# A change to a kernel

A Trainium2 kernel in Tile for eight cores. Each change is traced through the code before it is run; then its result is given, and at the end why.

## The inputs

From the reference program:

~~~python
D_MODEL = 2048
BATCH = 1
SEQ = 256
DEPTH = 1
MLSTM_WIDTH = D_MODEL // 2
MLSTM_HEADS = 4
MLSTM_V_DIM = MLSTM_WIDTH // MLSTM_HEADS
MLSTM_QK_DIM = MLSTM_V_DIM // 2
MLSTM_CHUNK = 64
CONV_WIDTH = 4
S5_WIDTH = D_MODEL - MLSTM_WIDTH
S5_GROUP = 16
S5_GROUPS = S5_WIDTH // S5_GROUP
S5_STATE = 64
DT_MIN = 1e-3
DT_MAX = 1e-1
D_MIX = MLSTM_WIDTH + S5_WIDTH
QK_COLS = 2 * MLSTM_HEADS * MLSTM_QK_DIM
V_COLS = MLSTM_HEADS * MLSTM_V_DIM
O_COLS = MLSTM_WIDTH
GATE_COLS = MLSTM_HEADS
IN_COLS = QK_COLS + V_COLS + O_COLS + 2 * GATE_COLS + S5_WIDTH
D_FF = ((8 * D_MODEL // 3 + 255) // 256) * 256
EPS = 1e-6
kernel_name = "macaron_mlstm_s5_hybrid"
~~~

The reference program's inputs, by name, type and shape, before any split over the cores:

~~~text
x: bfloat16 [1, 256, 2048]
ffn1_norm: bfloat16 [1, 2048]
ffn1_w1: bfloat16 [1, 2048, 5632]
ffn1_w3: bfloat16 [1, 2048, 5632]
ffn1_w2: bfloat16 [1, 5632, 2048]
mix_norm: bfloat16 [1, 2048]
w_in: bfloat16 [1, 2048, 4104]
conv_w: bfloat16 [1, 4, 1024]
conv_b: bfloat16 [1, 1024]
b_i: bfloat16 [1, 4]
b_f: bfloat16 [1, 4]
mlstm_norm: bfloat16 [1, 1024]
lam_re: bfloat16 [1, 64, 64]
lam_im: bfloat16 [1, 64, 64]
log_dt: bfloat16 [1, 64]
b_re: bfloat16 [1, 64, 64, 16]
b_im: bfloat16 [1, 64, 64, 16]
c_re: bfloat16 [1, 64, 16, 64]
c_im: bfloat16 [1, 64, 16, 64]
d_skip: bfloat16 [1, 64, 16]
w_glu: bfloat16 [1, 1024, 1024]
b_glu: bfloat16 [1, 1024]
w_out: bfloat16 [1, 2048, 2048]
ffn2_norm: bfloat16 [1, 2048]
ffn2_w1: bfloat16 [1, 2048, 5632]
ffn2_w3: bfloat16 [1, 2048, 5632]
ffn2_w2: bfloat16 [1, 5632, 2048]
final_norm: bfloat16 [2048]
~~~

## The kernel

This version passes the check below. Parts that the changes do not touch are left out, as marked.

~~~python
from concourse import mybir
import concourse.bass as bass
from concourse.masks import make_identity, make_upper_triangular
BF = mybir.dt.bfloat16
F32 = mybir.dt.float32
FP16 = mybir.dt.float16
G8 = [list(range(8))]
A8 = ("core_a", "core_b", "hbm")
H4 = ("core_a", "core_b")
ALU = mybir.AluOpType
AF = mybir.ActivationFunctionType
EPS = 1e-6
MAGIC = 12582912.0
DBG = False
def input_shard_spec():
    return {
        "ffn1_w1": (None, None, A8), "ffn1_w3": (None, None, A8), "ffn1_w2": (None, A8, None),
        "ffn2_w1": (None, None, A8), "ffn2_w3": (None, None, A8), "ffn2_w2": (None, A8, None),
        "b_i": (None, H4), "b_f": (None, H4), "mlstm_norm": (None, A8),
        "lam_re": (None, A8, None), "lam_im": (None, A8, None), "log_dt": (None, A8),
        "b_re": (None, A8, None, None), "b_im": (None, A8, None, None),
        "c_re": (None, A8, None, None), "c_im": (None, A8, None, None),
        "d_skip": (None, A8, None), "w_glu": (None, None, A8), "b_glu": (None, A8),
    }
def kernel(tc, ins, outs):
    nc = tc.nc
    out = outs[0]
    V, S, T, GP, SY = nc.vector, nc.scalar, nc.tensor, nc.gpsimd, nc.sync
    def dbg(name, ap, dt):
        if DBG:
            d = nc.dram_tensor("dbg_" + name, list(ap.shape), dt, kind="Internal")
            SY.dma_start(out=d.ap(), in_=ap)
    with tc.sbuf_pool(name="sb", bufs=1) as sb, tc.psum_pool(name="ps", bufs=1) as pp, \
            tc.manual_schedule(engines={mybir.EngineType.PE, mybir.EngineType.Activation, mybir.EngineType.DVE}):
        cnt = [0]
        def bank(i, shape, dt=F32):
            cnt[0] += 1
            return pp.tile(shape, dt, name=f"bk{i}_{cnt[0]}", tag=f"b{i}")
        def tl(name, shape, dt=F32, **kw):
            return sb.tile(shape, dt, name=name, **kw)
        def warm(n, b):
            pw_ = bank(b, [128, 512])
            for _ in range(n):
                T.matmul(pw_[:, 0:128], lhsT=onesb[:], rhs=onesb[:], start=True, stop=True)
        dep = mybir.DependencyInfo(mybir.DependencyClass.Sync, mybir.DependencyReason.DATA)
        chain = []
        def bulk(out_, in_, window=3, after=None):
            d = SY.dma_start(out=out_, in_=in_)
            if after is not None:
                tc.add_manual_dep(d.ins, after.ins.name, dep, reason="bulk load gate")
            if window and len(chain) >= window:
                tc.add_manual_dep(d.ins, chain[-window].ins.name, dep, reason="bulk load window")
            chain.append(d)
# ... lines 54 to 90 left out
        def dyn_small():
            SY.dma_start(out=xown, in_=ins["x"][0][bass.ds(pid * 32, 32), :])
            cw, cb = ins["conv_w"][0], ins["conv_b"][:, :]
            for i in range(2):
                SY.dma_start(out=prow[4 * i:4 + 4 * i, :], in_=cw[:, bass.ds(hd * 128 + 512 * i, 128)])
                SY.dma_start(out=prow[8 + i:9 + i, :], in_=cb[:, bass.ds(hd * 128 + 512 * i, 128)])
        def load_ffn(n, win, after=None, chunks=(0, 1, 2, 3)):
# ... lines 98 to 109 left out
        def load_w2(n):
            w2d = ins[n + "_w2"][0]
            w2 = []
            for c in range(4):
                w = tl(f"w2_{n}{c}", [128, 6, 512], BF, tag=f"w2_{c}")
                cs = slice(512 * c, 512 * c + 512)
                bulk(w[:, 0:5, :], w2d[0:640, cs].rearrange("(o p) c -> p o c", p=128))
                GP.memset(w[64:128, 5, :].bitcast(F32), 0.0)
                bulk(w[0:64, 5, :], w2d[640:704, cs])
                w2.append(w)
            return w2
# ... lines 121 to 125 left out
        onesf = tl("onesf", [128, 128])
        V.memset(onesf[:], 1.0)
        idh = tl("idh", [128, 128], FP16)
        V.tensor_copy(out=idh[:], in_=idb[:])
        idf = tl("idf", [128, 128])
        V.tensor_copy(out=idf[:], in_=idb[:])
# ... lines 132 to 159 left out
        qkp = tl("qkp", [128, 2, 259], BF)
        GP.memset(qkp[:, :, 0:3], 0.0)
        vsb = tl("vsb", [128, 2, 258], BF)
# ... lines 163 to 188 left out
        V.tensor_copy(out=colv[:, 0:64], in_=pcol[:])
        res0 = tl("res0", [128, 16, 32], tag="x0")
        cbh = tl("cbh", [128, 3])
        def late_columns():
            pcol2 = bank(7, [128, 12], BF)
            T.transpose(pcol2[:], prow[:], idb[0:12, 0:12])
            V.tensor_copy(out=colv[:, 64:76], in_=pcol2[:])
            V.tensor_scalar(out=cbh[:], in0=colv[:, 72:75], scalar1=0.5, scalar2=None, op0=ALU.mult)
            pr = bank(6, [128, 16, 32], BF)
            for o in range(16):
                T.transpose(pr[:, o, :], xown[:, o * 128:(o + 1) * 128], idb[0:32, 0:32])
            V.tensor_copy(out=res0[:], in_=pr[:])
# ... lines 201 to 228 left out
        wglu = tl("wglu", [128, 8, 128], BF)
        bulk(wglu[:], ins["w_glu"][0].rearrange("(o p) c -> p o c", p=128))
        state = {}
        gbf = tl("gbf", [128, 2])
        gnh = tl("gnh", [128, 128])
        def precompute_vec():
# ... lines 235 to 271 left out
            L = tl("L", [128, 2, 4, 5])
# ... lines 273 to 303 left out
            V.tensor_mul(out=w[:, 0], in0=a_[:], in1=lr)
            V.tensor_mul(out=t1[:], in0=b_, in1=li)
            V.tensor_add(out=w[:, 0], in0=w[:, 0], in1=t1[:])
            V.tensor_mul(out=w[:, 1], in0=b_, in1=lr)
            V.tensor_mul(out=t1[:], in0=a_[:], in1=li)
            V.tensor_sub(out=w[:, 1], in0=w[:, 1], in1=t1[:])
            for i in range(2):
                V.tensor_mul(out=w[:, i], in0=w[:, i], in1=dn[:])
            W = tl("W", [128, 2, 4, 4])
            t3 = tl("t3", [128, 4, 4])
            wb = [w[:, i].unsqueeze(2).broadcast_to([128, 4, 4]) for i in range(2)]
            V.tensor_mul(out=W[:, 0], in0=wb[0], in1=L[:, 0, :, 0:4])
            V.tensor_mul(out=t3[:], in0=wb[1], in1=L[:, 1, :, 0:4])
            V.tensor_sub(out=W[:, 0], in0=W[:, 0], in1=t3[:])
            V.tensor_mul(out=W[:, 1], in0=wb[0], in1=L[:, 1, :, 0:4])
            V.tensor_mul(out=t3[:], in0=wb[1], in1=L[:, 0, :, 0:4])
            V.tensor_add(out=W[:, 1], in0=W[:, 1], in1=t3[:])
            bf = tl("bf", [128, 2, 4, 16])
            V.tensor_copy(out=bf[:], in_=bn[:])
            Wb = [W[:, i].rearrange("p j e -> p e j").unsqueeze(3).broadcast_to([128, 4, 4, 16]) for i in range(2)]
            bb = [bf[:, i].unsqueeze(1).broadcast_to([128, 4, 4, 16]) for i in range(2)]
            q1 = tl("q1", [128, 576], tag="t2")[:, 0:256].rearrange("p (a b c) -> p a b c", a=4, b=4, c=16)
            q2 = tl("q2", [128, 576], tag="t3")[:, 0:256].rearrange("p (a b c) -> p a b c", a=4, b=4, c=16)
            for ri, (x0, y0, x1, y1, op) in enumerate(((0, 0, 1, 1, ALU.subtract), (0, 1, 1, 0, ALU.add))):
                V.tensor_mul(out=q1[:], in0=Wb[x0], in1=bb[y0])
                V.tensor_mul(out=q2[:], in0=Wb[x1], in1=bb[y1])
                for gm in range(2):
                    h_ = slice(64 * gm, 64 * gm + 64)
                    dst = Bd[h_, :, ri, :].rearrange("p e (j w) -> p e j w", w=160)[:, :, :, 16 * gm:16 * gm + 16]
                    V.tensor_tensor(out=dst, in0=q1[h_], in1=q2[h_], op=op)
            state["L"] = L
        def precompute_pe():
            L = state["L"]
# ... lines 337 to 344 left out
            V.tensor_scalar(out=c0[:, 1, :], in0=ctm[:, 1, :], scalar1=-1.0, scalar2=None, op0=ALU.mult)
            state["c0"] = c0
            g1 = tl("g1", [128, 576], tag="t0")[:, 0:512].rearrange("p (a b c) -> p a b c", a=4, b=4, c=32)
            g2 = tl("g2", [128, 576], tag="t1")[:, 0:512].rearrange("p (a b c) -> p a b c", a=4, b=4, c=32)
            Lb = [L[:, i, :, 1:5].rearrange("p j e -> p e j").unsqueeze(3).broadcast_to([128, 4, 4, 32]) for i in range(2)]
            cb_ = [ctm[:, i, :].rearrange("p (j w) -> p j w", w=32).unsqueeze(1).broadcast_to([128, 4, 4, 32]) for i in range(2)]
            dst = [Cz[:, :, i] for i in range(2)]
            V.tensor_mul(out=g1[:], in0=Lb[0], in1=cb_[0])
            GP.tensor_mul(out=g2[:], in0=Lb[1], in1=cb_[1])
            V.tensor_sub(out=dst[0], in0=g1[:], in1=g2[:])
            g3 = tl("g3", [128, 576], tag="t2")[:, 0:512].rearrange("p (a b c) -> p a b c", a=4, b=4, c=32)
            g4 = tl("g4", [128, 576], tag="t3")[:, 0:512].rearrange("p (a b c) -> p a b c", a=4, b=4, c=32)
            nL = tl("nL", [128, 4, 5])
            V.tensor_scalar(out=nL[:], in0=L[:, 1], scalar1=-1.0, scalar2=None, op0=ALU.mult)
            nLb = nL[:, :, 1:5].rearrange("p j e -> p e j").unsqueeze(3).broadcast_to([128, 4, 4, 32])
            V.tensor_mul(out=g3[:], in0=nLb, in1=cb_[0])
            GP.tensor_mul(out=g4[:], in0=Lb[0], in1=cb_[1])
            V.tensor_sub(out=dst[1], in0=g3[:], in1=g4[:])
            dgw = tl("dgw", [128, 8, 128], BF)
            for j in range(8):
                GP.tensor_scalar(out=dgw[:, j, :], in0=idb[:], scalar1=colv[:, 64 + j:65 + j], scalar2=None, op0=ALU.mult)
            state["dgw"] = dgw
        def precompute_k():
            c0 = state["c0"]
            pk = bank(4, [128, 4, 128])
            for d in range(4):
                for j in range(4):
                    for ri in range(2):
                        T.matmul(pk[:, d, 32 * j:32 * j + 32], lhsT=Bd[:, d, ri, 128 * j:128 * j + 128],
                                 rhs=c0[:, ri, 32 * j:32 * j + 32], start=ri == 0, stop=ri == 1)
            Tm = tl("Tm", [128, 4, 128], BF)
            V.scalar_tensor_tensor(out=Tm[:, 0, :], in0=idf[:], scalar=colv[:, 75:76], in1=pk[:, 0, :], op0=ALU.mult, op1=ALU.add)
            S.activation(out=Tm[:, 1:4, :], in_=pk[:, 1:4, :], func=AF.Copy)
            state["Tm"] = Tm
        def precompute_bt(es):
            if not es[0]:
                state["Bt"] = tl("Bt", [128, 4096], BF, tag="Bt")[:].rearrange("p (e r j s) -> p e r j s", e=4, r=2, j=4)
            Bt = state["Bt"]
            for e in es:
                pb = bank(5 if e % 2 == 0 else 4, [128, 2, 4, 128], BF)
                for ri in range(2):
                    for j in range(4):
                        T.transpose(pb[:, ri, j, :], Bd[:, e, ri, 128 * j:128 * j + 128], idb[:])
                (S.copy if e % 2 else V.tensor_copy)(out=Bt[:, e], in_=pb[:])
        precompute_vec()
        def ffn_w13_chunk(psf, w, c, xr):
            if c < 3:
                for kk in range(4):
                    for f in range(6):
                        mm13(psf, w, c, kk, f, xr)
            else:
                for f in (5, 0, 1, 2, 3, 4):
                    for kk in range(4):
                        mm13(psf, w, c, kk, f, xr)
        def mm13(psf, w, c, kk, f, xr):
            k = 4 * c + kk
            x_ = xr(k)
            if f < 5:
                T.matmul(psf[f][:, 0, :], lhsT=w[:, kk, 128 * f:128 * f + 128], rhs=x_, start=k == 0, stop=k == 15, skip_group_check=True)
                T.matmul(psf[f][:, 1, :], lhsT=w[:, kk, 768 + 128 * f:896 + 128 * f], rhs=x_, start=False, stop=k == 15, skip_group_check=True)
            else:
                T.matmul(psf[5][:, 0, :], lhsT=w[:, kk, 640:768], rhs=x_, start=k == 0, stop=k == 15, skip_group_check=True)
        def ffn_act(psf, rb, n):
            g = tl("g_" + n, [128, 6, 256], BF, tag="g")
            V.memset(g[64:128, 5, :], 0.0)
            pend = []
            def finish():
                if pend:
                    pt, f, s, h3 = pend.pop()
                    V.tensor_mul(out=g[pt, f, :], in0=s[pt, :], in1=h3)
            for f in (5, 0, 1, 2, 3, 4):
# ... lines 416 to 421 left out
                else:
# ... lines 423 to 426 left out
                    else:
                        V.tensor_mul(out=h, in0=psf[f][:], in1=rb[:].unsqueeze(1).broadcast_to([128, 2, 256]))
                    S.activation(out=s[pt, :], in_=h[pt, 0, :], func=AF.Silu)
                    h3 = h[pt, 1, :]
# ... lines 431 to 434 left out
        YB = ((6, 7), (0, 1), (2, 3), (4, 5))
        yst = {}
        def y_chunk(n, c, emit, scale, early=None):
            py = early[c] if early and c in early else [bank(YB[c][i], [128, 2, 256]) for i in range(2)]
            for dk in range(4):
# ... lines 440 to 447 left out
            for i in range(2):
                o_ = ys[:, :, 2 * i:2 * i + 2, :].rearrange("p s k t -> p k s t")
                i_ = py[i][:].rearrange("p k (s t) -> p k s t", t=32)
                if i == 1 and c == 3:
                    V.tensor_scalar(out=o_[:, 0], in0=i_[:, 0], scalar1=scale, scalar2=None, op0=ALU.mult)
                    S.activation(out=o_[:, 1], in_=i_[:, 1], func=AF.Copy, scale=scale)
                elif i == 0:
                    V.tensor_scalar(out=o_, in0=i_, scalar1=scale, scalar2=None, op0=ALU.mult)
                else:
                    S.activation(out=o_, in_=i_, func=AF.Copy, scale=scale)
            return ys
        rall_ = tl("rrall", [128, 4, 8, 128], BF)
# ... lines 460 to 462 left out
        class Exchange:
            def __init__(self, n, cc, sem0, res, gcol, do_ag):
                self.n, self.cc, self.sem0, self.res, self.gcol, self.do_ag = n, cc, sem0, res, gcol, do_ag
                self.rr = rrs
                self.xn = None
                self.inc = {}
                self.sq = {}
                if do_ag:
                    self.ag = ags
                    self.rall = tl(f"rall{n}", [128, 8, 32])
            def shared(self):
                return [self.rall[:]]
            def send(self, c, ys):
                self.inc[c] = self.cc.remote_dma_broadcast_einops(
                    self.rr[c], ys.rearrange("p s k t -> p s (k t)"), remote_sem=self.cc.sems[self.sem0 + c],
                    rearrange="R p S f -> S p R f")
            def reduce(self, c):
                n = self.n
                if c == 0:
                    self.xn = tl(f"xn{n}", [128, 16, 32], tag="x0" if n == "b" else "x1")
                self.cc.wait_inc(self.cc.sems[self.sem0 + c], self.inc[c], acquire=[self.rr[c]])
                psm = bank(6, [128, 4, 32])
                for r in range(8):
# ... lines 486 to 488 left out
                if self.do_ag:
                    xg = tl(f"xg{n}{c}", [128, 4, 32], BF, tag=f"xg{c}")
                    self.lastx = V.tensor_tensor(out=xg[:], in0=xn, in1=colv[:, self.gcol + 4 * c:self.gcol + 4 * c + 4].unsqueeze(2).broadcast_to([128, 4, 32]), op=ALU.mult)
                    self.inc[4 + c] = self.cc.remote_dma_broadcast_einops(
                        self.ag[c].rearrange("p s k t -> p s (k t)"), xg[:].rearrange("p k t -> p (k t)"),
                        remote_sem=self.cc.sems[self.sem0 + 4 + c], repeat="R p f -> S p R f")
                sq = tl(f"sq{n}{c}", [128, 4, 32], BF, tag=f"sq{c}")
                S.activation(out=sq[:], in_=xn, func=AF.Square)
                self.sq[c] = sq
            def ss(self, cs):
# ... lines 499 to 503 left out
                if 3 in cs:
                    n = self.n
                    lm = tl(f"lm{n}", [128, 32], tag="lm")
                    S.activation(out=lm[:], in_=self.pss[:], func=AF.Ln, scale=1.0 / 2048, bias=epsc[:])
                    self.r = tl(f"r{n}", [128, 32], tag="rown")
                    S.activation(out=self.r[:], in_=lm[:], func=AF.Exp, scale=-0.5)
                    if self.do_ag:
                        self.inc[8] = self.cc.remote_dma_broadcast_einops(
                            self.rall[:], self.r[:], remote_sem=self.cc.sems[self.sem0 + 8], repeat="R p f -> S p R f")
            def xr(self, c):
                self.cc.wait_inc(self.cc.sems[self.sem0 + 4 + c], self.inc[4 + c], acquire=[self.ag[c]])
            def rb(self):
                self.cc.wait_inc(self.cc.sems[self.sem0 + 8], self.inc[8], acquire=[self.rall[:]])
                return self.rall[:].rearrange("p r f -> p (r f)")
        yall = tl("yall", [128, 8, 256], BF)[:]
        rca = tl("rca", [128, 8, 1])
        ex1 = Exchange("a", None, 0, lambda: res0, 16, True)
        ex2 = Exchange("b", None, 10, lambda: ex1.xn, 32, True)
        ex3 = Exchange("c", None, 19, lambda: ex2.xn, 48, True)
        with tc.collective(replica_groups=G8, shared_outs=[rall_[:], agall[:], yall, rca[:]] + ex1.shared() + ex2.shared() + ex3.shared(), sems=28) as cc:
            ex1.cc = ex2.cc = ex3.cc = cc
            psf = [bank(i, [128, 2, 256]) for i in range(6)]
            for c in range(4):
# ... lines 527 to 532 left out
            def emit_w2(w2, g):
                def f_(o, c, dk):
                    for f in (5, 0, 1, 2, 3, 4):
                        T.matmul(o, lhsT=w2[c][:, f, 128 * dk:128 * dk + 128], rhs=g[:, f, :], start=f == 5, stop=f == 4)
                return f_
            def exchange_y(n, ex, emit, scale, fill=None, early=None):
                yst[n] = tl("ys" + n, [128, 4096], BF, tag="xT")
                for c in range(3):
                    ex.send(c, y_chunk(n, c, emit, scale, early))
                ex.reduce(0)
                ex.send(3, y_chunk(n, 3, emit, scale, early))
                ex.reduce(1)
                if fill:
                    fill(0)
                ex.reduce(2)
                if fill:
                    fill(1)
# ... lines 550 to 554 left out
            kg = bank(1, [128, 512])
            kk_ = kg[:, 0:256]
            pg = kg[:, 256:272].rearrange("p (t g) -> p t g", t=2)
            pv = [bank(2 + t, [128, 384]) for t in range(2)]
            state["xc"] = {}
            def xcopy(c):
                ex1.xr(c)
                xc = tl(f"xc{c}", [128, 1152], BF, tag=f"t{1 + c}")[:, 0:1024].rearrange("p (k t) -> p k t", k=4)
                state["last"] = V.tensor_copy(out=xc.rearrange("p k (s t) -> p k s t", t=32), in_=ex1.ag[c].rearrange("p s k t -> p s k t").rearrange("p s k t -> p k s t"))
                state["xc"][c] = xc
            def proj(c, what):
                xc = state["xc"][c]
                for w_ in what:
                    for kk in range(4):
                        k = 4 * c + kk
                        x_ = xc[:, kk, :]
                        if w_ == "u":
                            T.matmul(uq[:, 0, :], lhsT=wu[:, k, :], rhs=x_, start=k == 0, stop=k == 15, skip_group_check=True)
                        elif w_ == "q":
                            T.matmul(uq[:, 1, :], lhsT=wq[:, k, :], rhs=x_, start=False, stop=k == 15, skip_group_check=True)
                        elif w_ == "k":
                            T.matmul(kk_, lhsT=wk[:, k, :], rhs=x_, start=False, stop=k == 15, skip_group_check=True)
                        elif w_ == "g":
                            for t in range(2):
                                T.matmul(pg[:, t, :], lhsT=xc[:, kk, 128 * t:128 * t + 128], rhs=wvo[:, k, 384:392], start=k == 0 and t == 0, stop=k == 15,
                                         skip_group_check=True)
                        else:
                            t = int(w_)
                            T.matmul(pv[t][:], lhsT=xc[:, kk, 128 * t:128 * t + 128], rhs=wvo[:, k, 0:384], start=k == 0, stop=k == 15)
            S.preload_act_table_set("natural_log_exp_and_others")
            xcopy(0)
            proj(0, "ugq")
            ex1.reduce(3)
            proj(0, "k01")
            xcopy(1)
            precompute_k()
            ex1.ss((0, 1, 2, 3))
            proj(1, "ugqk01")
            xcopy(2)
            xcopy(3)
            w13b = load_ffn("ffn2", 3, state["last"], (0, 1))
            precompute_bt((0, 1, 2, 3))
            sm = bank(5, [128, 16])
            proj(2, "ugqk01")
            rbm = ex1.rb()
            for t in range(2):
                T.matmul(sm[:, t:t + 1], lhsT=rbm[0:1, 128 * t:128 * t + 128], rhs=onesf[0:1, 0:1], start=True, stop=True)
            rcol = tl("rcol", [128, 2])
            V.tensor_copy(out=rcol[:], in_=sm[:, 0:2])
            rcolh = tl("rcolh", [128, 2])
            V.tensor_scalar(out=rcolh[:], in0=rcol[:], scalar1=0.5, scalar2=None, op0=ALU.mult)
            proj(3, "ug")
            u_sb = tl("u_sb", [128, 4, 64], BF)
            V.tensor_tensor(out=u_sb[:], in0=uq[:, 0, :].rearrange("p (c s) -> p s c", s=4), in1=rbm.rearrange("p (c s) -> p s c", s=4), op=ALU.mult)
            gsel = tl("gsel", [128, 2, 8])
            for t in range(2):
                V.tensor_scalar(out=gsel[:, t, :], in0=pg[:, t, :], scalar1=rcol[:, t:t + 1], scalar2=None, op0=ALU.mult)
            lic = tl("lic", [128, 2])
            fc = tl("fc", [128, 2])
            V.tensor_scalar(out=fc[:], in0=gsel[:, :, bass.ds(vhd + 4, 1)].rearrange("p a b -> p (a b)"), scalar1=gbf[:, 1:2], scalar2=None, op0=ALU.add)
            na = tl("na", [128, 2])
            V.scalar_tensor_tensor(out=na[:], in0=fc[:], scalar=-1.0, in1=fc[:], op0=ALU.mult, op1=ALU.min)
            ef = tl("ef", [128, 2])
            S.activation(out=ef[:], in_=na[:], func=AF.Exp)
            l1 = tl("l1", [128, 2])
            S.activation(out=l1[:], in_=ef[:], func=AF.Ln, bias=onesf[:, 0:1])
            S.preload_act_table_set("silu_and_others")
            V.tensor_scalar(out=lic[:], in0=gsel[:, :, bass.ds(vhd, 1)].rearrange("p a b -> p (a b)"), scalar1=gbf[:, 0:1], scalar2=None, op0=ALU.add)
            proj(3, "qk")
            V.tensor_tensor(out=qkp[:, 0, 3:259], in0=uq[:, 1, :], in1=rbm, op=ALU.mult)
            lf = tl("lf", [128, 2])
            V.scalar_tensor_tensor(out=lf[:], in0=fc[:], scalar=0.0, in1=l1[:], op0=ALU.min, op1=ALU.subtract)
            V.tensor_tensor(out=qkp[:, 1, 3:259], in0=kk_, in1=rbm, op=ALU.mult)
            pe_ = bank(4, [128, 2, 4, 64])
            Bt, Tm, dgw = state["Bt"], state["Tm"], state["dgw"]
            def emit_e(ri):
                for j in range(4):
                    for s in range(4):
                        T.matmul(pe_[:, ri, j, :], lhsT=Bt[:, 3 - s, ri, j, :], rhs=u_sb[:, s, :], start=s == 0, stop=s == 3)
            emit_e(0)
            T.matmul(sm[:, 2:3], lhsT=triu[:], rhs=lf[:, 0:1], start=True, stop=True)
            T.matmul(sm[:, 3:4], lhsT=triu[:], rhs=lf[:, 1:2], start=True, stop=False)
            T.matmul(sm[:, 3:4], lhsT=onesf[:], rhs=lf[:, 0:1], start=False, stop=True)
            emit_e(1)
            Fc = tl("Fc", [128, 2])
            V.tensor_copy(out=Fc[:], in_=sm[:, 2:4])
            ac = tl("ac", [128, 2])
            V.tensor_sub(out=ac[:], in0=lic[:], in1=Fc[:])
            pa = bank(6, [1, 256])
            for t in range(2):
                T.matmul(pa[:, 128 * t:128 * t + 128], lhsT=ac[:, t:t + 1], rhs=idf[:], start=True, stop=True)
            pcv = bank(0, [128, 2, 256])
            for i in range(2):
                for j in range(4):
                    T.matmul(pcv[:, i, :], lhsT=dgw[:, 4 * i + j, :], rhs=qkp[:, i, j:j + 256], start=j == 0, stop=j == 3)
            pM = bank(1, [128, 384])
            T.matmul(pM[:, 0:128], lhsT=idb[:], rhs=cmask[:], start=True, stop=False, skip_group_check=True)
            T.matmul(pM[:, 256:384], lhsT=idb[:], rhs=cmask[:], start=False, stop=False, skip_group_check=True)
            proj(3, "0")
            sc, nsn, decay, rot = state["sc"], state["nsn"], state["decay"], state["rot"]
            cosb = sc[:, 0, :, 0:64].unsqueeze(1).broadcast_to([128, 2, 4, 64])
            sin_, nsin = sc[:, 1, :, 0:64], nsn[:]
            za = tl("za", [128, 1152], BF, tag="t0")[:, 0:512].rearrange("p (a b c) -> p a b c", a=2, b=4)
            zb = tl("zb", [128, 1152], BF, tag="t1")[:, 0:512].rearrange("p (a b c) -> p a b c", a=2, b=4)
            zz = tl("zz", [128, 1152], BF, tag="t2")[:, 0:512]
            xa = tl("xa", [128, 1152], BF, tag="t3")[:, 0:504].rearrange("p (a b c) -> p a b c", a=2, b=4)
            xb = zb.rearrange("p a b c -> p (a b c)")[:, 0:504].rearrange("p (a b c) -> p a b c", a=2, b=4)
            V.tensor_tensor(out=za[:], in0=pe_[:], in1=cosb, op=ALU.mult)
            mrow = tl("mrow", [1, 256])
            V.tensor_tensor_scan(out=mrow[:], data0=pa[:], data1=nrowc[:], initial=0.0, op0=ALU.max, op1=ALU.max)
            T.matmul(pM[:, 0:256], lhsT=onesf[0:1, :], rhs=mrow[:], start=False, stop=True, skip_group_check=True)
            T.matmul(pM[:, 256:384], lhsT=onesf[0:1, :], rhs=mrow[:, 128:256], start=False, stop=True, skip_group_check=True)
            V.tensor_tensor(out=zb[:, 0], in0=pe_[:, 1], in1=sin_, op=ALU.mult)
            V.tensor_tensor(out=zb[:, 1], in0=pe_[:, 0], in1=nsin, op=ALU.mult)
            V.tensor_add(out=za[:], in0=za[:], in1=zb[:])
            V.tensor_tensor_scan(out=zz, data0=decay[:].rearrange("p a b c -> p (a b c)"),
                                 data1=za.rearrange("p a b c -> p (a b c)"), initial=0.0, op0=ALU.mult, op1=ALU.add)
            zv = zz.rearrange("p (a b c) -> p a b c", a=2, b=4)
            qk = tl("qk", [128, 2, 256], BF)
            for i in range(2):
                S.activation(out=qk[:, i, :], in_=pcv[:, i, :], func=AF.Silu, bias=colv[:, 72 + i:73 + i])
            S.preload_act_table_set("exp_and_others")
            pS = bank(4, [128, 384])
            T.matmul(pS[:, 0:256], lhsT=qk[:, 1, 0:128], rhs=qk[:, 0, :], start=True, stop=True)
            T.matmul(pS[:, 256:384], lhsT=qk[:, 1, 128:256], rhs=qk[:, 0, 128:256], start=True, stop=True)
            for t in range(2):
                T.matmul(sm[:, 4 + t:5 + t], lhsT=mrow[:, 128 * t:128 * t + 128], rhs=onesf[0:1, 0:1], start=True, stop=True)
            py = bank(6, [128, 4, 64])
            for s in range(4):
                for s0 in range(s + 1):
                    T.matmul(py[:, s, :], lhsT=Tm[:, s - s0, :], rhs=u_sb[:, s0, :], start=s == 0 and s0 == 0, stop=False, skip_group_check=True)
            proj(3, "1")
            Dm = tl("Dm", [128, 384])
            S.activation(out=Dm[:, 0:256], in_=pM[:, 0:256], func=AF.Exp, scale=-1.0, bias=ac[:, 0:1])
            S.activation(out=Dm[:, 256:384], in_=pM[:, 256:384], func=AF.Exp, scale=-1.0, bias=ac[:, 1:2])
            rc = rot[:, 0].unsqueeze(1).broadcast_to([128, 2, 4, 64])[:, :, :, 0:63]
            V.tensor_tensor(out=xa[:], in0=zv[:, :, :, 0:63], in1=rc, op=ALU.mult)
            V.tensor_tensor(out=xb[:, 0], in0=zv[:, 1, :, 0:63], in1=rot[:, 2, :, 0:63], op=ALU.mult)
            V.tensor_tensor(out=xb[:, 1], in0=zv[:, 0, :, 0:63], in1=rot[:, 1, :, 0:63], op=ALU.mult)
            V.tensor_add(out=Xp[:, :, :, 1:64], in0=xa[:], in1=xb[:])
            mt = tl("mt", [128, 2])
            V.tensor_add(out=mt[:], in0=sm[:, 4:6], in1=Fc[:])
            Pm = tl("Pm", [128, 384], BF)
            V.scalar_tensor_tensor(out=Pm[:], in0=pS[:], scalar=128.0 ** -0.5, in1=Dm[:], op0=ALU.mult, op1=ALU.mult)
            em = tl("em", [128, 2])
            S.activation(out=em[:], in_=mt[:], func=AF.Exp, scale=-1.0)
            S.preload_act_table_set("gelu_apprx_tanh_and_others")
            for s in range(4):
                for ri in range(2):
                    for j in range(4):
                        T.matmul(py[32 * j:32 * j + 32, s, :], lhsT=Cz[:, s, ri, j, :], rhs=Xp[:, ri, j, :], start=False, stop=ri == 1,
                                 tile_position=(0, 32 * j), skip_group_check=True)
            ysb = tl("ysb", [128, 256], BF)
            S.activation(out=ysb[:].rearrange("p (c s) -> p s c", s=4), in_=py[:], func=AF.Gelu_apprx_tanh)
            yinc = cc.remote_dma_broadcast_einops(yall, ysb[:], remote_sem=cc.sems[9], repeat="R p f -> S p R f")
            for t in range(2):
                S.activation(out=vsb[:, t, 0:256], in_=pv[t][:, 0:256], func=AF.Copy, scale=rcol[:, t:t + 1])
            tho = tl("tho", [128, 2, 128])
            og = tl("og", [128, 2, 128])
            pN = [bank(0 + t, [128, 257]) for t in range(2)]
            T.matmul(pN[0][:], lhsT=Pm[:, 0:128], rhs=vsb[:, 0, 0:257], start=True, stop=True)
            T.matmul(pN[1][:], lhsT=Pm[:, 128:256], rhs=vsb[:, 0, 0:257], start=True, stop=False)
            T.matmul(pN[1][:], lhsT=Pm[:, 256:384], rhs=vsb[:, 1, 0:257], start=False, stop=True)
            warm(14, 7)
            ssn = tl("ssn", [128, 2])
            sqj = tl("sqj", [128, 256], BF)
            sqk = tl("sqk", [128, 256], BF)
            den = tl("den", [128, 2])
            dnm = tl("dnm", [128, 2])
            S.activation(out=sqj[:], in_=pN[0][:, 0:256], func=AF.Square, accum_out=ssn[:, 0:1])
            for t in range(2):
                V.tensor_scalar(out=dnm[:, t:t + 1], in0=pN[t][:, 256:257], scalar1=-1.0, scalar2=em[:, t:t + 1], op0=ALU.mult, op1=ALU.max)
                V.tensor_scalar(out=den[:, t:t + 1], in0=pN[t][:, 256:257], scalar1=dnm[:, t:t + 1], scalar2=None, op0=ALU.max)
            S.activation(out=sqk[:], in_=pN[1][:, 0:256], func=AF.Square, accum_out=ssn[:, 1:2])
            vv = tl("vv", [128, 2])
            V.scalar_tensor_tensor(out=vv[:], in0=den[:], scalar=EPS, in1=den[:], op0=ALU.mult, op1=ALU.mult)
            V.scalar_tensor_tensor(out=vv[:], in0=ssn[:], scalar=1.0 / 256, in1=vv[:], op0=ALU.mult, op1=ALU.add)
            fac = tl("fac", [128, 2])
            GP.tensor_tensor(out=fac[:], in0=vv[:], in1=mhalf[:], op=ALU.pow)
            for t in range(2):
                S.activation(out=tho[:, t, :], in_=pv[t][:, 256:384], func=AF.Tanh, scale=rcolh[:, t:t + 1])
            for t in range(2):
                V.scalar_tensor_tensor(out=og[:, t, :], in0=tho[:, t, :], scalar=1.0, in1=gnh[:], op0=ALU.add, op1=ALU.mult)
            yh = tl("yh", [128, 256])
            V.tensor_scalar(out=yh[:], in0=ysb[:], scalar1=0.5, scalar2=None, op0=ALU.mult)
            hm = tl("hm", [128, 2, 128], BF)
            pT = bank(5, [128, 256], BF)
            hT = tl("hT", [128, 2, 256], BF)
            for t in range(2):
                V.scalar_tensor_tensor(out=hm[:, t, :], in0=pN[t][:, bass.ds(vhalf * 128, 128)], scalar=fac[:, t:t + 1], in1=og[:, t, :], op0=ALU.mult, op1=ALU.mult)
                T.transpose(pT[:, 128 * t:128 * t + 128], hm[:, t, :], idb[:])
            V.tensor_copy(out=hT[:, 0, :], in_=pT[:])
            def emit_wo(o, c, dk, i):
                D = 4 * c + dk
                T.matmul(o, lhsT=wo[:, i, 128 * D:128 * D + 128], rhs=hT[:, i, :], start=i == 0 and dk % 2 == 0, stop=i == 1, skip_group_check=True)
            cc.wait_inc(cc.sems[9], yinc, acquire=[yall])
            pz = bank(4, [128, 256])
            for r in range(8):
                T.matmul(pz[:], lhsT=wglu[:, r, :], rhs=yall[:, r, :], start=r == 0, stop=r == 7)
            early = {}
            for c in (0, 1, 2):
                early[c] = [bank(YB[c][i], [128, 2, 256]) for i in range(2)]
                for dk in range(4):
                    emit_wo(early[c][dk // 2][:, dk % 2, :], c, dk, 0)
            tz = tl("tz", [128, 576], tag="t2")[:, 0:256]
            S.activation(out=tz[:], in_=pz[:], func=AF.Tanh, scale=0.5, bias=cbh[:, 2:3])
            V.scalar_tensor_tensor(out=hT[:, 1, :], in0=tz[:], scalar=1.0, in1=yh[:], op0=ALU.add, op1=ALU.mult)
            dbg("hT", hT[:], BF)
            dbg("xn1", ex1.xn[:], F32)
            exchange_y("b", ex2, emit_wo, 1.0, None, early)
            psf = [bank(i, [128, 2, 256]) for i in range(6)]
            for c in range(4):
                ex2.xr(c)
                ffn_w13_chunk(psf, w13b[c], c, lambda k, c=c: ex2.ag[c][:, :, k - 4 * c, :])
                if c == 0:
                    ex2.reduce(3)
                    w13b.extend(load_ffn("ffn2", 3, ex2.lastx, (2, 3)))
                    w2b = load_w2("ffn2")
                    S.preload_act_table_set("natural_log_exp_and_others")
                if c == 1:
                    ex2.ss((0, 1, 2, 3))
                    S.preload_act_table_set("silu_and_others")
            rbf = ex2.rb()
            rb2 = tl("rb2", [128, 256], tag="rb")
            V.tensor_copy(out=rb2[:], in_=rbf)
            g = ffn_act(psf, rb2, "b")
            exchange_y("c", ex3, emit_w2(w2b, g), 0.5)
            S.preload_act_table_set("natural_log_exp_and_others")
            pfin = bank(7, [128, 1])
            def ss_col(c):
                for k in range(4):
                    for a in range(4):
                        T.matmul(pfin[32 * a:32 * a + 32, :], lhsT=ex3.sq[c][:, k, :], rhs=onesb[:, 0:1], start=c == 0 and k == 0,
                                 stop=c == 3 and k == 3, tile_position=(0, 32 * a), skip_group_check=True)
            po = [bank(c, [128, 2, 4, 128], BF) for c in range(4)]
            def out_transpose(c):
                ex3.xr(c)
                for h in range(2):
                    for k in range(4):
                        for a in range(4):
                            T.transpose(po[c][32 * a:32 * a + 32, h, k, :], ex3.ag[c][:, 4 * h + a, k, :], idb[:], tile_position=(0, 32 * a))
            warm(6, 5)
            ex3.reduce(3)
            for c in range(4):
                ss_col(c)
            lmf = tl("lmf", [128, 1])
            S.activation(out=lmf[:], in_=pfin[:], func=AF.Ln, scale=1.0 / 2048, bias=epsc[:])
            rf = tl("rf", [128, 1])
            S.activation(out=rf[:], in_=lmf[:], func=AF.Exp, scale=-0.5)
            rinc = cc.remote_dma_broadcast_einops(rca[:], rf[:], remote_sem=cc.sems[27], repeat="R p f -> S p R f")
            for c in range(4):
                out_transpose(c)
            cc.wait_inc(cc.sems[27], rinc, acquire=[rca[:]])
            rsel = tl("rsel", [128, 2])
            rtmp = tl("rtmp", [128, 4])
            for h in range(2):
                V.scalar_tensor_tensor(out=rtmp[:], in0=rca[:, 4 * h:4 * h + 4, :].rearrange("p r f -> p (r f)"), scalar=1.0, in1=mask4[:],
                                       op0=ALU.mult, op1=ALU.mult, accum_out=rsel[:, h:h + 1])
            osb = tl("osb", [128, 4096], BF, tag="xT")[:].rearrange("p (h d) -> p h d", h=2)
            def out_piece(c, h, eng):
                ds = slice(512 * c, 512 * c + 512)
                if eng is V:
                    V.tensor_scalar(out=osb[:, h, ds], in0=po[c][:, h].rearrange("p a b -> p (a b)"), scalar1=rsel[:, h:h + 1], scalar2=None, op0=ALU.mult)
                else:
                    S.activation(out=osb[:, h, ds], in_=po[c][:, h].rearrange("p a b -> p (a b)"), func=AF.Copy, scale=rsel[:, h:h + 1])
            pieces = ((0, 0, V), (0, 1, S), (1, 0, V), (1, 1, V), (2, 0, S), (2, 1, V), (3, 0, V), (3, 1, S))
            for c, h, eng in pieces:
# ... lines 822 to 826 left out
~~~

## The check

Each version is built for the chip and then run in the instruction-level simulator with its race detector on. The run must end, and the outputs must be finite and agree with the reference within bounds. A version can fail by a data race, a semaphore race, a deadlock, NaN or inf, wrong values, a read of memory that it has not written, or a refusal by the build. The simulator fills memory that was never written with NaN and refuses most reads of bytes that still belong to an earlier tile. Tile gives a tile its slot at its first write; tiles of one tag take their slots in the order in which the code first writes them, while other ready work may be reordered; a deadlock over slots is found when the kernel is built.

## Change 1, to the kernel above

~~~diff
--- before.py
+++ after.py
@@ -620,11 +620,10 @@
             S.activation(out=l1[:], in_=ef[:], func=AF.Ln, bias=onesf[:, 0:1])
             S.preload_act_table_set("silu_and_others")
             V.tensor_scalar(out=lic[:], in0=gsel[:, :, bass.ds(vhd, 1)].rearrange("p a b -> p (a b)"), scalar1=gbf[:, 0:1], scalar2=None, op0=ALU.add)
-            proj(3, "qk")
+            proj(3, "q")
             V.tensor_tensor(out=qkp[:, 0, 3:259], in0=uq[:, 1, :], in1=rbm, op=ALU.mult)
             lf = tl("lf", [128, 2])
             V.scalar_tensor_tensor(out=lf[:], in0=fc[:], scalar=0.0, in1=l1[:], op0=ALU.min, op1=ALU.subtract)
-            V.tensor_tensor(out=qkp[:, 1, 3:259], in0=kk_, in1=rbm, op=ALU.mult)
             pe_ = bank(4, [128, 2, 4, 64])
             Bt, Tm, dgw = state["Bt"], state["Tm"], state["dgw"]
             def emit_e(ri):
@@ -632,14 +631,27 @@
                     for s in range(4):
                         T.matmul(pe_[:, ri, j, :], lhsT=Bt[:, 3 - s, ri, j, :], rhs=u_sb[:, s, :], start=s == 0, stop=s == 3)
             emit_e(0)
+            emit_e(1)
+            proj(3, "k")
+            V.tensor_tensor(out=qkp[:, 1, 3:259], in0=kk_, in1=rbm, op=ALU.mult)
             T.matmul(sm[:, 2:3], lhsT=triu[:], rhs=lf[:, 0:1], start=True, stop=True)
             T.matmul(sm[:, 3:4], lhsT=triu[:], rhs=lf[:, 1:2], start=True, stop=False)
             T.matmul(sm[:, 3:4], lhsT=onesf[:], rhs=lf[:, 0:1], start=False, stop=True)
-            emit_e(1)
+            sc, nsn, decay, rot = state["sc"], state["nsn"], state["decay"], state["rot"]
+            cosb = sc[:, 0, :, 0:64].unsqueeze(1).broadcast_to([128, 2, 4, 64])
+            sin_, nsin = sc[:, 1, :, 0:64], nsn[:]
+            za = tl("za", [128, 1152], BF, tag="t0")[:, 0:512].rearrange("p (a b c) -> p a b c", a=2, b=4)
+            zb = tl("zb", [128, 1152], BF, tag="t1")[:, 0:512].rearrange("p (a b c) -> p a b c", a=2, b=4)
+            zz = tl("zz", [128, 1152], BF, tag="t2")[:, 0:512]
+            xa = tl("xa", [128, 1152], BF, tag="t3")[:, 0:504].rearrange("p (a b c) -> p a b c", a=2, b=4)
+            xb = zb.rearrange("p a b c -> p (a b c)")[:, 0:504].rearrange("p (a b c) -> p a b c", a=2, b=4)
+            V.tensor_tensor(out=za[:], in0=pe_[:], in1=cosb, op=ALU.mult)
             Fc = tl("Fc", [128, 2])
             V.tensor_copy(out=Fc[:], in_=sm[:, 2:4])
             ac = tl("ac", [128, 2])
             V.tensor_sub(out=ac[:], in0=lic[:], in1=Fc[:])
+            V.tensor_tensor(out=zb[:, 0], in0=pe_[:, 1], in1=sin_, op=ALU.mult)
+            V.tensor_tensor(out=zb[:, 1], in0=pe_[:, 0], in1=nsin, op=ALU.mult)
             pa = bank(6, [1, 256])
             for t in range(2):
                 T.matmul(pa[:, 128 * t:128 * t + 128], lhsT=ac[:, t:t + 1], rhs=idf[:], start=True, stop=True)
@@ -650,23 +662,16 @@
             pM = bank(1, [128, 384])
             T.matmul(pM[:, 0:128], lhsT=idb[:], rhs=cmask[:], start=True, stop=False, skip_group_check=True)
             T.matmul(pM[:, 256:384], lhsT=idb[:], rhs=cmask[:], start=False, stop=False, skip_group_check=True)
-            proj(3, "0")
-            sc, nsn, decay, rot = state["sc"], state["nsn"], state["decay"], state["rot"]
-            cosb = sc[:, 0, :, 0:64].unsqueeze(1).broadcast_to([128, 2, 4, 64])
-            sin_, nsin = sc[:, 1, :, 0:64], nsn[:]
-            za = tl("za", [128, 1152], BF, tag="t0")[:, 0:512].rearrange("p (a b c) -> p a b c", a=2, b=4)
-            zb = tl("zb", [128, 1152], BF, tag="t1")[:, 0:512].rearrange("p (a b c) -> p a b c", a=2, b=4)
-            zz = tl("zz", [128, 1152], BF, tag="t2")[:, 0:512]
-            xa = tl("xa", [128, 1152], BF, tag="t3")[:, 0:504].rearrange("p (a b c) -> p a b c", a=2, b=4)
-            xb = zb.rearrange("p a b c -> p (a b c)")[:, 0:504].rearrange("p (a b c) -> p a b c", a=2, b=4)
-            V.tensor_tensor(out=za[:], in0=pe_[:], in1=cosb, op=ALU.mult)
             mrow = tl("mrow", [1, 256])
             V.tensor_tensor_scan(out=mrow[:], data0=pa[:], data1=nrowc[:], initial=0.0, op0=ALU.max, op1=ALU.max)
             T.matmul(pM[:, 0:256], lhsT=onesf[0:1, :], rhs=mrow[:], start=False, stop=True, skip_group_check=True)
             T.matmul(pM[:, 256:384], lhsT=onesf[0:1, :], rhs=mrow[:, 128:256], start=False, stop=True, skip_group_check=True)
-            V.tensor_tensor(out=zb[:, 0], in0=pe_[:, 1], in1=sin_, op=ALU.mult)
-            V.tensor_tensor(out=zb[:, 1], in0=pe_[:, 0], in1=nsin, op=ALU.mult)
+            for t in range(2):
+                T.matmul(sm[:, 4 + t:5 + t], lhsT=mrow[:, 128 * t:128 * t + 128], rhs=onesf[0:1, 0:1], start=True, stop=True)
+            mt = tl("mt", [128, 2])
+            proj(3, "0")
             V.tensor_add(out=za[:], in0=za[:], in1=zb[:])
+            V.tensor_add(out=mt[:], in0=sm[:, 4:6], in1=Fc[:])
             V.tensor_tensor_scan(out=zz, data0=decay[:].rearrange("p a b c -> p (a b c)"),
                                  data1=za.rearrange("p a b c -> p (a b c)"), initial=0.0, op0=ALU.mult, op1=ALU.add)
             zv = zz.rearrange("p (a b c) -> p a b c", a=2, b=4)
@@ -677,13 +682,11 @@
             pS = bank(4, [128, 384])
             T.matmul(pS[:, 0:256], lhsT=qk[:, 1, 0:128], rhs=qk[:, 0, :], start=True, stop=True)
             T.matmul(pS[:, 256:384], lhsT=qk[:, 1, 128:256], rhs=qk[:, 0, 128:256], start=True, stop=True)
-            for t in range(2):
-                T.matmul(sm[:, 4 + t:5 + t], lhsT=mrow[:, 128 * t:128 * t + 128], rhs=onesf[0:1, 0:1], start=True, stop=True)
+            proj(3, "1")
             py = bank(6, [128, 4, 64])
             for s in range(4):
                 for s0 in range(s + 1):
                     T.matmul(py[:, s, :], lhsT=Tm[:, s - s0, :], rhs=u_sb[:, s0, :], start=s == 0 and s0 == 0, stop=False, skip_group_check=True)
-            proj(3, "1")
             Dm = tl("Dm", [128, 384])
             S.activation(out=Dm[:, 0:256], in_=pM[:, 0:256], func=AF.Exp, scale=-1.0, bias=ac[:, 0:1])
             S.activation(out=Dm[:, 256:384], in_=pM[:, 256:384], func=AF.Exp, scale=-1.0, bias=ac[:, 1:2])
@@ -692,8 +695,8 @@
             V.tensor_tensor(out=xb[:, 0], in0=zv[:, 1, :, 0:63], in1=rot[:, 2, :, 0:63], op=ALU.mult)
             V.tensor_tensor(out=xb[:, 1], in0=zv[:, 0, :, 0:63], in1=rot[:, 1, :, 0:63], op=ALU.mult)
             V.tensor_add(out=Xp[:, :, :, 1:64], in0=xa[:], in1=xb[:])
-            mt = tl("mt", [128, 2])
-            V.tensor_add(out=mt[:], in0=sm[:, 4:6], in1=Fc[:])
+            for t in range(2):
+                V.tensor_scalar(out=vsb[:, t, 0:256], in0=pv[t][:, 0:256], scalar1=rcol[:, t:t + 1], scalar2=None, op0=ALU.mult)
             Pm = tl("Pm", [128, 384], BF)
             V.scalar_tensor_tensor(out=Pm[:], in0=pS[:], scalar=128.0 ** -0.5, in1=Dm[:], op0=ALU.mult, op1=ALU.mult)
             em = tl("em", [128, 2])
@@ -707,27 +710,26 @@
             ysb = tl("ysb", [128, 256], BF)
             S.activation(out=ysb[:].rearrange("p (c s) -> p s c", s=4), in_=py[:], func=AF.Gelu_apprx_tanh)
             yinc = cc.remote_dma_broadcast_einops(yall, ysb[:], remote_sem=cc.sems[9], repeat="R p f -> S p R f")
-            for t in range(2):
-                S.activation(out=vsb[:, t, 0:256], in_=pv[t][:, 0:256], func=AF.Copy, scale=rcol[:, t:t + 1])
             tho = tl("tho", [128, 2, 128])
             og = tl("og", [128, 2, 128])
-            pN = [bank(0 + t, [128, 257]) for t in range(2)]
-            T.matmul(pN[0][:], lhsT=Pm[:, 0:128], rhs=vsb[:, 0, 0:257], start=True, stop=True)
-            T.matmul(pN[1][:], lhsT=Pm[:, 128:256], rhs=vsb[:, 0, 0:257], start=True, stop=False)
-            T.matmul(pN[1][:], lhsT=Pm[:, 256:384], rhs=vsb[:, 1, 0:257], start=False, stop=True)
-            warm(14, 7)
+            for t, (a, b) in enumerate(((0, 0), (1, 0), (2, 1))):
+                T.matmul(sm[:, 6 + min(t, 1):7 + min(t, 1)], lhsT=Pm[:, 128 * a:128 * a + 128], rhs=vsb[:, b, 256:257], start=t < 2, stop=t != 1, skip_group_check=True)
+            pN = [bank(0 + t, [128, 256]) for t in range(2)]
+            T.matmul(pN[0][:], lhsT=Pm[:, 0:128], rhs=vsb[:, 0, 0:256], start=True, stop=True)
+            T.matmul(pN[1][:], lhsT=Pm[:, 128:256], rhs=vsb[:, 0, 0:256], start=True, stop=False)
+            T.matmul(pN[1][:], lhsT=Pm[:, 256:384], rhs=vsb[:, 1, 0:256], start=False, stop=True)
+            warm(22, 7)
             ssn = tl("ssn", [128, 2])
             sqj = tl("sqj", [128, 256], BF)
             sqk = tl("sqk", [128, 256], BF)
             den = tl("den", [128, 2])
             dnm = tl("dnm", [128, 2])
-            S.activation(out=sqj[:], in_=pN[0][:, 0:256], func=AF.Square, accum_out=ssn[:, 0:1])
-            for t in range(2):
-                V.tensor_scalar(out=dnm[:, t:t + 1], in0=pN[t][:, 256:257], scalar1=-1.0, scalar2=em[:, t:t + 1], op0=ALU.mult, op1=ALU.max)
-                V.tensor_scalar(out=den[:, t:t + 1], in0=pN[t][:, 256:257], scalar1=dnm[:, t:t + 1], scalar2=None, op0=ALU.max)
-            S.activation(out=sqk[:], in_=pN[1][:, 0:256], func=AF.Square, accum_out=ssn[:, 1:2])
             vv = tl("vv", [128, 2])
+            V.scalar_tensor_tensor(out=dnm[:], in0=sm[:, 6:8], scalar=-1.0, in1=em[:], op0=ALU.mult, op1=ALU.max)
+            V.tensor_tensor(out=den[:], in0=sm[:, 6:8], in1=dnm[:], op=ALU.max)
             V.scalar_tensor_tensor(out=vv[:], in0=den[:], scalar=EPS, in1=den[:], op0=ALU.mult, op1=ALU.mult)
+            S.activation(out=sqj[:], in_=pN[0][:], func=AF.Square, accum_out=ssn[:, 0:1])
+            V.scalar_tensor_tensor(out=sqk[:], in0=pN[1][:], scalar=1.0, in1=pN[1][:], op0=ALU.mult, op1=ALU.mult, accum_out=ssn[:, 1:2])
             V.scalar_tensor_tensor(out=vv[:], in0=ssn[:], scalar=1.0 / 256, in1=vv[:], op0=ALU.mult, op1=ALU.add)
             fac = tl("fac", [128, 2])
             GP.tensor_tensor(out=fac[:], in0=vv[:], in1=mhalf[:], op=ALU.pow)
@@ -737,6 +739,13 @@
                 V.scalar_tensor_tensor(out=og[:, t, :], in0=tho[:, t, :], scalar=1.0, in1=gnh[:], op0=ALU.add, op1=ALU.mult)
             yh = tl("yh", [128, 256])
             V.tensor_scalar(out=yh[:], in0=ysb[:], scalar1=0.5, scalar2=None, op0=ALU.mult)
+            cc.wait_inc(cc.sems[9], yinc, acquire=[yall])
+            pz = bank(4, [128, 256])
+            for r in range(8):
+                T.matmul(pz[:], lhsT=wglu[:, r, :], rhs=yall[:, r, :], start=r == 0, stop=r == 7)
+            tz = tl("tz", [128, 576], tag="t2")[:, 0:256]
+            S.activation(out=tz[:], in_=pz[:], func=AF.Tanh, scale=0.5, bias=cbh[:, 2:3])
+            warm(6, 7)
             hm = tl("hm", [128, 2, 128], BF)
             pT = bank(5, [128, 256], BF)
             hT = tl("hT", [128, 2, 256], BF)
@@ -744,21 +753,16 @@
                 V.scalar_tensor_tensor(out=hm[:, t, :], in0=pN[t][:, bass.ds(vhalf * 128, 128)], scalar=fac[:, t:t + 1], in1=og[:, t, :], op0=ALU.mult, op1=ALU.mult)
                 T.transpose(pT[:, 128 * t:128 * t + 128], hm[:, t, :], idb[:])
             V.tensor_copy(out=hT[:, 0, :], in_=pT[:])
+            V.scalar_tensor_tensor(out=hT[:, 1, :], in0=tz[:], scalar=1.0, in1=yh[:], op0=ALU.add, op1=ALU.mult)
+            warm(5, 7)
             def emit_wo(o, c, dk, i):
                 D = 4 * c + dk
                 T.matmul(o, lhsT=wo[:, i, 128 * D:128 * D + 128], rhs=hT[:, i, :], start=i == 0 and dk % 2 == 0, stop=i == 1, skip_group_check=True)
-            cc.wait_inc(cc.sems[9], yinc, acquire=[yall])
-            pz = bank(4, [128, 256])
-            for r in range(8):
-                T.matmul(pz[:], lhsT=wglu[:, r, :], rhs=yall[:, r, :], start=r == 0, stop=r == 7)
             early = {}
-            for c in (0, 1, 2):
+            for c in (0,):
                 early[c] = [bank(YB[c][i], [128, 2, 256]) for i in range(2)]
                 for dk in range(4):
                     emit_wo(early[c][dk // 2][:, dk % 2, :], c, dk, 0)
-            tz = tl("tz", [128, 576], tag="t2")[:, 0:256]
-            S.activation(out=tz[:], in_=pz[:], func=AF.Tanh, scale=0.5, bias=cbh[:, 2:3])
-            V.scalar_tensor_tensor(out=hT[:, 1, :], in0=tz[:], scalar=1.0, in1=yh[:], op0=ALU.add, op1=ALU.mult)
             dbg("hT", hT[:], BF)
             dbg("xn1", ex1.xn[:], F32)
             exchange_y("b", ex2, emit_wo, 1.0, None, early)
~~~

### Trace

**1. The hunks, in order.**
- `proj(3, "qk")` becomes `proj(3, "q")`. The `kk_` read into `qkp[:, 1, 3:259]` leaves its old place (kg, bank 1).
- `emit_e(1)` moves up beside `emit_e(0)` (pe_, bank 4). `proj(3, "k")` and the `kk_` read follow, ahead of the triu matmuls (sm, bank 5).
- za, zb, zz, xa (tags t0 to t3) are declared earlier. The za and zb products move ahead of pa, pcv, pM and the mrow scan.
- The `sm[:, 4:6]` matmuls and the mt add move up, and `proj(3, "0")` moves down.
- `proj(3, "1")` goes before py (bank 6).
- The vsb copies go from ScalarE to VectorE, before Pm.
- The denominator goes to `sm[:, 6:8]`, and pN shrinks from 257 to 256 columns (banks 0 and 1). Warm counts change on bank 7.
- dnm and den become two-column operations. The second square sum moves to VectorE: `in0=pN[1][:]`, `in1=pN[1][:]`.
- The wait on `cc.sems[9]`, pz (bank 4) and tz (tag t2) move before hm.
- hT row 1 is written earlier, and early holds only chunk 0.

**2. k projection and kg.** Can pM take bank 1 before kk_ is complete? PE issues emit_e, then `proj(3, "k")` with k = 12..15 and stop at 15, then triu, pa, pcv, pM. pcv reads `qkp[:, i, j:j + 256]` for i = 1, which needs the moved VectorE write of `qkp[:, 1, 3:259]`. On VectorE the order is qkp row 0, lf, qkp row 1, and none of these waits on a later PE instruction. `start=False` on k still adds to the bits set by trips 0 to 2, since nothing started a new group in bank 1 in between. The order stands: kk_ is read before pM is written.

**3. pe_ and the t tags.** za reads all of pe_, and both emit_e calls now come first on PE. zb row 0 reads `pe_[:, 1]` and row 1 reads `pe_[:, 0]`, both written. Do the earlier tiles still hold data that is needed? xc0, xc1, xc2 sit in t1, t2, t3, and their last readers are `proj(0..2)`, all earlier on PE. The remaining projections read xc3 in t4. The old precompute tiles in t0 were read before the projections. zz (t2) is followed by tz (t2), and the xa and xb products read zz before the Tanh writes tz. pS (bank 4) needs pe_ released, and the releasing reads are ahead of the mrow scan on VectorE.

**4. sm columns.** Columns 4 and 5: matmuls t = 0, 1 write 4:5 and 5:6 with mrow `[1,128]` as lhsT. Fc already copied 2:4, and a `start=True` clears bits, not data. The mt add follows these matmuls, and em reads mt later.

The three new denominator trips are:
- t=0, (a,b)=(0,0): column 6:7, start true, stop true.
- t=1, (1,0): column 7:8, start true, stop false.
- t=2, (2,1): column 7:8, start false, stop true, adding `Pm[:, 256:384]` times `vsb[:, 1, 256:257]`.

No other start falls in bank 5 between trips 1 and 2, so column 7 is the full sum. Column 256 of vsb is the one the old `0:257` operand read. The new VectorE copies write only 0:256, so it is preserved. pT (bank 5) is first written by the transpose of hm. hm needs fac, and fac needs vv, which comes after dnm and den have read 6:8.

**5. dnm and den.** `V.scalar_tensor_tensor(out=dnm[:], in0=sm[:, 6:8], scalar=-1.0, in1=em[:], ...)` has one PSUM tensor and one SBUF tensor of shape [128,2]. den has the same mix, `sm[:, 6:8]` with `dnm[:]`. The values are max(-n, em), then max(n, that), as before.

**6. vsb on VectorE.** `in0=pv[t][:, 0:256]` is PSUM, and the scalar is `rcol` in SBUF. It reads banks 2 and 3 after `proj(3, "0")` and `proj(3, "1")`. Could VectorE wait on PE while PE waits on VectorE? `proj(3, "1")` comes after pS on PE, and pS waits on qk (Silu of pcv), which needs nothing from VectorE after the qkp writes. The Cz matmuls, which wait on Xp, come after `proj(3, "1")`. There is no cycle.

**7. Second square sum.** The line is `V.scalar_tensor_tensor(out=sqk[:], in0=pN[1][:], scalar=1.0, in1=pN[1][:], op0=ALU.mult, op1=ALU.mult, accum_out=ssn[:, 1:2])`. `pN = [bank(0 + t, [128, 256]) for t in range(2)]`, and bank calls `pp.tile` on the PSUM pool, so both tensor inputs are in PSUM. Is that legal? "PSUM — Partial Sum Buffer" in the Trainium skill says a VectorE instruction may take at most one tensor input from PSUM, and the chip reads a second one as zeros without an error. The exemptions are pointer scalars and the MATCH_VALUE_LOAD pairs, and neither applies: in1 is a full [128,256] tensor. That both inputs name the same bytes is not an exemption either.

Every other printed VectorE line with two tensors has at most one in PSUM: Tm has idf with pk, za has pe_ with cosb, Pm has pS with Dm, and hm has pN[t] with og. The removed code squared pN[1] on ScalarE, with one input. The form is therefore new to this kernel.

If the build lets it through and the chip's rule is modelled, each product is x * 0, so `ssn[:, 1]` = 0. vv column 1 keeps only `EPS * den * den`, and fac becomes about 1000/den, far above the true factor. Tokens 128 to 255 would be badly scaled. If the builder enforces the operand rule, the kernel is refused earlier.

**8. The moved wait and pz.** `cc.wait_inc(cc.sems[9], yinc, acquire=[yall])` still follows the send, and the send depends only on Gelu of py. Does any core wait before sending? PE reaches pz after pN and `warm(22, 7)`, neither of which depends on a remote value. The semaphore has one increment source and one wait. pz in bank 4 follows pS, whose reader Pm is earlier. yh is written before hT row 1 uses it, and hT row 1 is now written before any emit_wo with i = 1.

**9. Early chunks.** `early[0]` takes banks 6 and 7: py has been read by Gelu, and the warm tiles are finished in PE order. Chunks 1 and 2 now take the `else` of `early[c] if early and c in early else [...]`, as chunk 3 already did. Their banks 0, 1 (pN, last read by hm) and 2, 3 (pv, last read by tho) are free by then. The emit part of y_chunk is left out, so how it chooses i cannot be read here.

**10. Weighing.** Steps 2 to 6 and 8 show ordered accesses, complete accumulation groups and no wait cycle. Step 9 rests partly on an unseen line. Step 7 is a broken operand rule on every schedule. A refusal comes before any run, and since the version is built for the chip, refusal is the likelier first failure. Wrong values are second, if only the simulator applies the rule. A pass remains possible if neither models it. The forecast is that the build refuses the second PSUM tensor input of the sqk instruction.

Verdict before the run: the build refuses it (chance of passing: 20 in 100).

### Result

The version was refused by the build.

~~~text
AssertionError: scalar_tensor_tensor: in0 and in1 cannot both be in PSUM; an instruction reads at most one non-scalar input from PSUM (copy one to SBUF first)
~~~

## Trying a fix

Step 7 found this fault: the message's in0 and in1 are both `pN[1][:]`, a bank-1 PSUM tile, in the `sqk` line. One factor must come from SBUF. A float32 copy in tag t3, whose `xa` is finished, keeps the square on VectorE.

~~~diff
--- before.py
+++ after.py
@@ -730,5 +730,7 @@
             V.scalar_tensor_tensor(out=vv[:], in0=den[:], scalar=EPS, in1=den[:], op0=ALU.mult, op1=ALU.mult)
             S.activation(out=sqj[:], in_=pN[0][:], func=AF.Square, accum_out=ssn[:, 0:1])
-            V.scalar_tensor_tensor(out=sqk[:], in0=pN[1][:], scalar=1.0, in1=pN[1][:], op0=ALU.mult, op1=ALU.mult, accum_out=ssn[:, 1:2])
+            pn1 = tl("pn1", [128, 576], tag="t3")[:, 0:256]
+            V.tensor_copy(out=pn1, in_=pN[1][:])
+            V.scalar_tensor_tensor(out=sqk[:], in0=pN[1][:], scalar=1.0, in1=pn1, op0=ALU.mult, op1=ALU.mult, accum_out=ssn[:, 1:2])
             V.scalar_tensor_tensor(out=vv[:], in0=ssn[:], scalar=1.0 / 256, in1=vv[:], op0=ALU.mult, op1=ALU.add)
             fac = tl("fac", [128, 2])
~~~

The multiply now reads one PSUM tensor and one SBUF tensor, and the float32 copy leaves the sum unchanged. Tag t3 already holds 576 float32 columns, so no space is added; `xa` was last read by the earlier VectorE add into `Xp`. The refusal came before any run, so a fault in the reordered accesses or the left-out emit lines of `y_chunk` may still show. A pass is likely. Chance of passing: 84 in 100.

The patched version passed the check.

The pass confirms that the operand form was what the build refused, and that the reordered accesses run clean in the simulator; the patched version was not run on a chip. The patch cures the fault and keeps the square on VectorE. It adds one VectorE copy of `pN[1]`, whose tile takes its slot in tag t3. Squaring on ScalarE, as for `pN[0]`, was the other place to mend.

## Why change 1 failed

The deciding rule is the limit of one non-scalar PSUM input for each instruction, given by the message and, for VectorE, by the Trainium skill's PSUM page. Naming the same bytes twice is no exemption. Before the change ScalarE squared `pN[1][:, 0:256]` as its single tensor input, and each printed two-tensor VectorE line that read PSUM took its other tensor from SBUF.

On a chip. The build refuses this version, so no program exists and nothing reaches a chip.

The trace in hindsight. The forecast was right, and step 7 decided it, with the right line and rule.

Step 6 is false where it says pS waits on qk, "which needs nothing from VectorE after the qkp writes". pcv follows the `pa` matmuls on PE, and these read `ac`, which VectorE writes after both qkp rows. By step 3 pS also needs the za and zb reads of `pe_`. All of those stand ahead of the vsb copies on VectorE, so the finding of no cycle holds.

Step 8 is false in "one increment source": `repeat=` pushes from 8 cores, 2 each, make 16 on `cc.sems[9]`. It is also false that pN does not depend on a remote value: it reads `vsb`, which is scaled by `rcol`, and `rcol` comes from the received `rbm`. That receipt belongs to the earlier `ex1` exchange. The wait itself executes nothing by default; it makes this core's later reads and writes of `yall` wait for the count, and it follows this core's own send, so it cannot hold back that send.

Step 9 rested partly on the left-out body of `y_chunk`. The patched version's pass settles the doubts on reordering for the simulator only, and no second fault showed.

To carry over. When an elementwise square or product moves from a one-input ScalarE activation to a two-tensor VectorE instruction, find the pool of each tensor operand. Passing one PSUM tile as both `in0` and `in1` breaks the limit of one PSUM tensor input.
